# A change to a kernel

A Trainium2 kernel in Tile for eight cores. Each change is traced through the code before it is run; then its result is given, and at the end why.

## The inputs

From the reference program:

~~~python
D_MODEL = 1024
BATCH = 1
SEQ = 256
DEPTH = 2
EPS = 1e-6
PLE_DIM = 256
N_BRANCHES = 4
CONV_CH = 512
CONV_K = 31
SSM_HEADS = 8
SSM_HEAD_DIM = 64
SSM_INNER = SSM_HEADS * SSM_HEAD_DIM
SSM_GROUPS = 2
SSM_STATE = 64
SSM_CONV = 5
SSM_CONV_CH = SSM_INNER + 2 * SSM_GROUPS * SSM_STATE
SSM_CHUNK = 128
ATT_PATTERNS = ((128, 1), (512, 4), (2048, 16))
ATT_GROUPS = len(ATT_PATTERNS)
ATT_HEADS = 8
ATT_HEAD_DIM = 64
ATT_WIDTH = ATT_HEADS * ATT_HEAD_DIM
REL_BUCKETS = 32
REL_MAX_DIST = 1024
FNET_GROUPS = 4
FNET_GROUP_DIM = 128
FNET_WIDTH = FNET_GROUPS * FNET_GROUP_DIM
FFN_DIM = 2816
N_EXPERTS = 8
TOP_K = 2
EXPERT_DIM = 3584
ATT_IN_COLS = 3 * ATT_GROUPS * ATT_WIDTH
CONV_IN_COLS = 2 * CONV_CH
SSM_IN_COLS = SSM_INNER + SSM_CONV_CH + 2 * SSM_HEADS
FNET_IN_COLS = FNET_WIDTH
OFF_CONV = ATT_IN_COLS
OFF_SSM = OFF_CONV + CONV_IN_COLS
OFF_FNET = OFF_SSM + SSM_IN_COLS
IN_COLS = OFF_FNET + FNET_IN_COLS
kernel_name = 'hybrid_parallel_mixer_encoder'
~~~

The reference program's inputs, by name, type and shape, before any split over the cores:

~~~text
x: bfloat16 [1, 256, 1024]
p: bfloat16 [2, 1, 256, 256]
rel_bias: bfloat16 [32, 24]
norm_mix: bfloat16 [2, 1024]
w_in: bfloat16 [2, 1024, 7440]
conv_dw: bfloat16 [2, 31, 512]
conv_dw_b: bfloat16 [2, 512]
conv_ln_g: bfloat16 [2, 512]
conv_ln_b: bfloat16 [2, 512]
conv_out: bfloat16 [2, 512, 1024]
ssm_conv_w: bfloat16 [2, 5, 768]
ssm_conv_b: bfloat16 [2, 768]
ssm_a_log: bfloat16 [2, 2, 8]
ssm_dt_bias: bfloat16 [2, 2, 8]
ssm_d: bfloat16 [2, 8]
ssm_norm: bfloat16 [2, 512]
ssm_out: bfloat16 [2, 512, 1024]
attn_out: bfloat16 [2, 512, 1024]
fnet_out: bfloat16 [2, 512, 1024]
w_gate: bfloat16 [2, 4, 1024, 1024]
b_gate: bfloat16 [2, 4, 1024]
w_out: bfloat16 [2, 1024, 1024]
norm_ffn: bfloat16 [2, 1024]
ffn_w1: bfloat16 [1, 1024, 2816]
ffn_w3: bfloat16 [1, 1024, 2816]
ffn_w2: bfloat16 [1, 2816, 1024]
moe_router: bfloat16 [1, 1024, 8]
moe_w1: bfloat16 [1, 8, 1024, 3584]
moe_w3: bfloat16 [1, 8, 1024, 3584]
moe_w2: bfloat16 [1, 8, 3584, 1024]
ple_gate: bfloat16 [2, 1024, 1024]
ple_proj: bfloat16 [2, 256, 1024]
final_norm: bfloat16 [1024]
~~~

## The kernel

This version passes the check below. Parts that the changes do not touch are left out, as marked.

~~~python
import math
import numpy as np
import ml_dtypes
import concourse.bass as bass
from concourse import mybir
BF = mybir.dt.bfloat16
F32 = mybir.dt.float32
AF = mybir.ActivationFunctionType
OP = mybir.AluOpType
AX = mybir.AxisListType
C8 = ("core_a", "core_b", "hbm")
G = [list(range(8))]
DBG = None
OFF_CONV, OFF_SSM, OFF_FNET = 4608, 5632, 6928
EPS = 1e-6
NSLOT = 14
NTF = 8
PACE = 4
CAP = 128
WARM = {'A0': 1, 'A1': 5, 'B0': 1, 'B1': 1, 'O0': 14, 'O1': 14, 'P0': 12, 'P1': 12, 'F': 8, 'S': 11, 'M': 6, 'X': 1, 'Y': 6}
def input_shard_spec():
    return {
# ... lines 23 to 33 left out
def _bucket(rel):
    half, max_exact = 16, 8
    n = np.abs(rel)
    large = max_exact + (np.log(np.maximum(n, 1) / max_exact) / math.log(1024 / max_exact) * (half - max_exact)).astype(np.int32)
    large = np.minimum(large, half - 1)
    return np.where(rel > 0, half, 0) + np.where(n < max_exact, n, large)
def _consts():
# ... lines 41 to 74 left out
    io = np.tile(np.arange(1, 129, dtype=np.float32)[None], (128, 1))
# ... lines 76 to 78 left out
def kernel(tc, ins, outs):
    nc = tc.nc
    V, S, T, P, Y = nc.vector, nc.scalar, nc.tensor, nc.gpsimd, nc.sync
    pid = Y.partition_id()
    cst = {k: nc.inline_tensor(v, name="cst_" + k) for k, v in _consts().items()}
    fd = nc.dram_tensor("fd_scratch", [3, 512], BF)
    A_, B_ = slice(0, 64), slice(64, 128)
    with tc.sbuf_pool(name="cp", bufs=1) as cp, tc.sbuf_pool(name="wp", bufs=1) as wp, \
# ... lines 87 to 89 left out
        def uid(p):
            cnt[0] += 1
            return f"{p}{cnt[0]}"
        def ps(dt=F32):
            return pp.tile([128, 512 if dt == F32 else 1024], dt, tag="ps", name=uid("ps"))
        def tf(n=256, dt=F32):
            return tp.tile([128, n], dt, tag=f"t{n}{dt}", name=uid("t"), bufs=(NTF if n == 256 and dt == F32 else 2 if dt == F32 else 4))
        def sm(n):
            return tp.tile([128, n], F32, tag=f"sm{n}", name=uid("sm"), bufs=4)
        def dbg(name, ap):
            if DBG is not None:
                DBG(tc, name, ap)
        issued = []
        hold, pace, held = [None], [PACE], [None, 0]
        def dep(inst, on, why):
            tc.add_manual_dep(inst.ins, on.ins.name, mybir.DependencyInfo(mybir.DependencyClass.Sync, mybir.DependencyReason.DATA), reason=why)
        def wdma(**kw):
            d = Y.dma_start(**kw)
            if len(issued) >= pace[0]:
                dep(d, issued[-pace[0]], "pace")
            if hold[0] is not None:
                held[:] = [hold[0], pace[0]]
                hold[0] = None
            if held[1]:
                dep(d, held[0], "release")
                held[1] -= 1
            issued.append(d)
            return d
        def slot(name):
            return wp.tile([128, 4096], BF, tag="w", name=name, bufs=NSLOT)
        pg, ph = pid // 4, pid // 2
        SZ, SX, SB, SC, SDT = OFF_SSM, OFF_SSM + 512, OFF_SSM + 1024, OFF_SSM + 1152, OFF_SSM + 1280
        def qkv(j, g):
            return pid * 64 + (j * 3 + g) * 512
        W = [dict(), dict()]
        def load_in(l, mid=None):
            w = W[l]
            win = ins["w_in"][l].rearrange("(k p) f -> p k f", p=128)
            w["wa"] = slot(f"wa{l}")[:].rearrange("p (k f) -> p k f", k=8)
            for o, off in enumerate([qkv(0, 2), pid * 64 + OFF_CONV, qkv(1, 2), pid * 64 + OFF_CONV + 512,
                                     pid * 64 + SX, pg * 64 + SB, pid * 64 + SZ, pg * 64 + SC]):
                wdma(out=w["wa"][:, :, o * 64:o * 64 + 64], in_=win[:, :, bass.ds(off, 64)])
                if mid and o == 2:
                    mid()
            w["wx"] = wp.tile([128, 8, 130], BF, tag="wx", name=f"wx{l}", bufs=2)
            for e in range(2):
                wdma(out=w["wx"][:, :, e:e + 1], in_=win[:, :, bass.ds(pid + (SDT + 8 * e), 1)])
        def load_in_b(l):
            w = W[l]
            win = ins["w_in"][l].rearrange("(k p) f -> p k f", p=128)
            w["wb"] = slot(f"wb{l}")[:].rearrange("p (k f) -> p k f", k=8)
            for o, off in enumerate([qkv(0, 0), qkv(0, 1), qkv(1, 0), qkv(1, 1), qkv(2, 0), qkv(2, 1), qkv(2, 2)]):
                wdma(out=w["wb"][:, :, o * 64:o * 64 + 64], in_=win[:, :, bass.ds(off, 64)])
            wdma(out=w["wx"][:, :, 2:130], in_=win[:, :, bass.ds(ph * 128 + OFF_FNET, 128)])
        def load_gate(l, quarters=range(4)):
            w = W[l]
            if "gate" not in w:
                w["gate"] = slot(f"wg{l}")[:].rearrange("p (i k f) -> p i k f", i=4, k=8)
            for i in quarters:
                wdma(out=w["gate"][:, i], in_=ins["w_gate"][l, i].rearrange("(k p) f -> p k f", p=128))
        def load_rest(l):
            w = W[l]
            d = slot(f"wd{l}")[:].rearrange("p (j k f) -> p j k f", j=4, k=8)
            w["ac"], w["sf"], w["out"], w["pg"] = d[:, 0], d[:, 1], d[:, 2], d[:, 3]
            wdma(out=d[A_, 0], in_=ins["attn_out"][l].rearrange("(r p) f -> p r f", p=64))
            wdma(out=d[B_, 0], in_=ins["conv_out"][l].rearrange("(r p) f -> p r f", p=64))
            wdma(out=d[A_, 1], in_=ins["ssm_out"][l].rearrange("(r p) f -> p r f", p=64))
            wdma(out=d[B_, 1], in_=ins["fnet_out"][l].rearrange("(r p) f -> p r f", p=64))
            wdma(out=d[:, 2], in_=ins["w_out"][l].rearrange("(k p) f -> p k f", p=128))
            wdma(out=d[:, 3], in_=ins["ple_gate"][l].rearrange("(k p) f -> p k f", p=128))
            w["pp"] = wp.tile([128, 2, 128], BF, tag="wpp", name=f"wpp{l}", bufs=2)
            wdma(out=w["pp"][:], in_=ins["ple_proj"][l].rearrange("(k p) f -> p k f", p=128))
        FW = {}
        def load_ffn():
            FW["w1"] = slot("fw1")[:, 0:2816].rearrange("p (k f) -> p k f", k=8)
            FW["w3"] = slot("fw3")[:, 0:2816].rearrange("p (k f) -> p k f", k=8)
            FW["w2"] = slot("fw2")[:, 0:3072].rearrange("p (k f) -> p k f", k=3)
            for k in range(0, 8, 2):
                for n in ("w1", "w3"):
                    wdma(out=FW[n][:, k:k + 2], in_=ins["ffn_" + n][0].rearrange("(k p) f -> p k f", p=128)[:, k:k + 2])
            for j in range(3):
                n = min(128, 352 - j * 128)
                wdma(out=FW["w2"][0:n, j, :], in_=ins["ffn_w2"][0, j * 128:j * 128 + n, :])
        MW = [None] * 7
        def load_moe(piece):
            ch, part = divmod(piece, 3)
            cs_ = slice(ch * 512, (ch + 1) * 512)
            if part == 0:
                MW[ch] = []
            if part < 2:
                m = slot(f"m{piece}")[:].rearrange("p (k f) -> p k f", k=8)
                src = ins["moe_w1" if part == 0 else "moe_w3"][0, 0].rearrange("(k p) f -> p k f", p=128)
                for k in range(0, 8, 2):
                    wdma(out=m[:, k:k + 2], in_=src[:, k:k + 2, cs_])
            else:
                m = slot(f"m{piece}")[:].rearrange("p (k f) -> p k f", k=4)
                for k in range(4):
                    wdma(out=m[:, k:k + 1], in_=ins["moe_w2"][0, 0, ch * 512 + k * 128:ch * 512 + (k + 1) * 128, :].rearrange("(k p) f -> p k f", p=128))
            MW[ch].append(m)
        ET = mybir.EngineType
        order = tc.manual_schedule(engines={ET.PE, ET.Activation, ET.DVE, ET.Pool})
        order.__enter__()
        dum = cp.tile([1, 2], F32, name="dum")
        V.memset(dum[:], 1.0)
        S.activation(dum[:], dum[:], AF.Square)
        xt = ap_.tile([128, 2, 1024], BF, tag="g1", name="xt")
        for a in range(2):
            Y.dma_start(out=xt[:, a, :], in_=ins["x"][0, a * 128:(a + 1) * 128, :])
        ident = cp.tile([128, 128], BF, name="ident")
        S.dma_start(out=ident[:], in_=cst["ident"][:])
        rows = cp.tile([32, 128], BF, name="rows")
        V.memset(rows[:], 0.0)
        NM, NMO, NF, NFIN, BG = 0, 16, 17, 19, 20
        CDW, CV, SW, SBI, SNG = 0, 32, 38, 58, 62
        rowl = cp.tile([64, 128], BF, name="rowl")
        V.memset(rowl[:], 0.0)
        pk = cp.tile([128, 2880], BF, name="pk")
        S.dma_start(out=rows[NM:NM + 16], in_=ins["norm_mix"].rearrange("l (k p) -> (l k) p", p=128))
        S.dma_start(out=rowl[CDW:CDW + 30], in_=ins["conv_dw"][:, 0:30].rearrange("l (i e) c -> l i (e c)", e=2))
        S.dma_start(out=pk[:, 0:832], in_=cst["pk"][:, 0:832])
        rb = cp.tile([33, 3, 1], BF, name="rb")
        V.memset(rb[:], 1.0)
        def conv_rows():
            Y.dma_start(out=rowl[CDW + 30:CDW + 32, A_], in_=ins["conv_dw"][:, 30, :])
            for j, nm in enumerate(["conv_dw_b", "conv_ln_g", "conv_ln_b"]):
                Y.dma_start(out=rowl[CV + 2 * j:CV + 2 * j + 2, B_], in_=ins[nm][:, :])
        load_in(0, conv_rows)
        load_in_b(0)
        f32c = cp.tile([128, 257], F32, name="f32c")
        identf, iota = f32c[:, 0:128], f32c[:, 128:256]
        iotap = f32c[:, 256:257]
        oh = ap_.tile([33, 3, 512], BF, tag="g2", name="oh")
        ppid = P.partition_id()
        ppg = ppid // 4
        scr = cp.tile([1, 20], BF, name="scr")
        P.dma_start(out=scr[:, 0:4], in_=ins["ssm_dt_bias"].rearrange("l d o -> o (l d)"))
        P.dma_start(out=scr[:, 4:8], in_=ins["ssm_a_log"].rearrange("l d o -> o (l d)"))
        P.dma_start(out=scr[:, 8:10], in_=ins["ssm_d"].rearrange("l o -> o l"))
        P.dma_start(out=scr[:, 10:18], in_=cst["oh8"][bass.ds(ppid, 1), :])
        P.dma_start(out=rb[0:32], in_=ins["rel_bias"].rearrange("b (g h) -> b g h", h=8)[:, :, bass.ds(ppid, 1)])
        P.dma_start(out=oh[:], in_=cst["oh"][:])
        scw, scb = ins["ssm_conv_w"].rearrange("l k c -> (l k) c"), ins["ssm_conv_b"][:, :]
        P.dma_start(out=rowl[SW:SW + 10, A_], in_=scw[:, bass.ds(ppid * 64, 64)])
        P.dma_start(out=rowl[SW:SW + 10, B_], in_=scw[:, bass.ds(ppg * 64 + 512, 64)])
        P.dma_start(out=rowl[SW + 10:SW + 20, B_], in_=scw[:, bass.ds(ppg * 64 + 640, 64)])
        P.dma_start(out=rowl[SBI:SBI + 2, A_], in_=scb[:, bass.ds(ppid * 64, 64)])
        P.dma_start(out=rowl[SBI:SBI + 2, B_], in_=scb[:, bass.ds(ppg * 64 + 512, 64)])
        P.dma_start(out=rowl[SBI + 2:SBI + 4, B_], in_=scb[:, bass.ds(ppg * 64 + 640, 64)])
        P.dma_start(out=rowl[SNG:SNG + 2, A_], in_=ins["ssm_norm"][:, bass.ds(ppid * 64, 64)])
# ... lines 239 to 244 left out
        dcw = cp.tile([128, 128], BF, name="dcw")
        def later_loads():
            apid = S.partition_id()
            S.dma_start(out=dcw[:], in_=cst["dc"][bass.ds(apid % 2, 1)].rearrange("o p f -> (o p) f"))
            S.dma_start(out=f32c[:], in_=cst["f32"][:])
        load_gate(0)
        load_rest(0)
        xown = cp.tile([128, 2, 128], BF, name="xown")
        Y.dma_start(out=xown[:], in_=ins["x"][0].rearrange("(a p) f -> p a f", p=128)[:, :, bass.ds(pid * 128, 128)])
        pt = cp.tile([128, 2, 2, 256], BF, name="pt")
        for l in range(2):
            Y.dma_start(out=pt[:, l], in_=ins["p"][l, 0].rearrange("(a p) f -> p a f", p=128))
        wrt = cp.tile([128, 8], BF, name="wrt")
        Y.dma_start(out=wrt[:], in_=ins["moe_router"][0])
        load_ffn()
        def load_rest1():
            pace[0] = PACE
            load_gate(1, range(2, 4))
            load_rest(1)
            moe(3)
            pace[0] = 3
            moe(9)
        nextp = [0]
        def moe(n):
            for _ in range(n):
                load_moe(nextp[0])
                nextp[0] += 1
        onesb = cp.tile([128, 128], BF, name="onesb")
        V.memset(onesb[:], 1.0)
        mhalf = cp.tile([128, 2], F32, name="mhalf")
        P.memset(mhalf[:], -0.5)
        epst = cp.tile([128, 1], F32, name="epst")
        V.memset(epst[:], EPS)
        c2 = sm(2)
        for a in range(2):
            jk = ap_.tile([128, 1024], BF, tag="g3", name=uid("jk"))
            S.activation(jk[:], xt[:, a, :], AF.Square, accum_out=c2[:, a:a + 1])
        col = cp.tile([128, 128], F32, name="col")
        nmx = cp.tile([128, 16], F32, name="nmx")
# ... lines 284 to 286 left out
        hg = ap_.tile([128, 8, 256], BF, tag="hg", name="hg0")
# ... lines 288 to 297 left out
        frow = ap_.tile([1, 3, 512], BF, tag="yr", name="frow")
        H = ap_.tile([128, 3, 2, 256], BF, tag="yr", name="Hk")
        def bias_rows():
            for g in range(3):
                pf = ps()
                T.matmul(pf[0:1, :], rb[:, g, :], oh[:, g, :], start=True, stop=True)
                if g == 1:
                    S.copy(frow[:, g, :], pf[0:1, :])
                else:
                    V.tensor_copy(frow[:, g, :], pf[0:1, :])
        def bias_dma():
            for g in range(3):
                P.dma_start(out=H[:, g], in_=bass.AP(fd[:].tensor, g * 512, [[1, 128], [128, 2], [1, 256]]))
        def pview(ap):
            return ap.rearrange("p (i b r) -> p b i r", b=2, r=2)
        TB = []
        def bias_tables():
            for a in range(2):
                pT = ps()
                for kk in range(2):
                    T.matmul(pT[:, 0:256], selh[:, kk, a * 128:(a + 1) * 128], H[:, 0, kk, :], start=(kk == 0), stop=(kk == 1))
                for g in (1, 2):
                    for kk in range(2):
                        T.matmul(pT[:, 128 + g * 128:256 + g * 128].rearrange("p (i r) -> p i r", r=2), selh[:, kk, a * 128:(a + 1) * 128], pview(H[:, g, kk, :])[:, a], start=(kk == 0), stop=(kk == 1))
                t = cp.tile([128, 512], BF, name=f"TB{a}")
                S.copy(t[:], pT[:])
                TB.append(t)
        PR = []
        hs_box = []
        coll = cp.tile([128, 64], F32, name="coll")
        scf = cp.tile([128, 18], F32, name="scf")
        bgh = cp.tile([128, 8], F32, name="bgh")
        def params_pe():
            pr2 = ps(BF)
            T.transpose(pr2[:, 0:64], rowl[:, :], ident[0:64, 0:64])
            V.tensor_copy(coll[:], pr2[:, 0:64])
            psc = ps()
            T.matmul(psc[:, 0:18], onesb[0:1, :], scr[:, 0:18], start=True, stop=True)
            V.tensor_copy(scf[:], psc[:, 0:18])
        def params_late():
            pr2 = ps(BF)
            T.transpose(pr2[:, 0:32], rows[:, :], ident[0:32, 0:32])
            V.tensor_copy(col[:, 0:32], pr2[:, 0:32])
            V.tensor_scalar(bgh[:], col[:, BG:BG + 8], 0.5, None, OP.mult)
        def params1(l):
            e_ = V
            q = {"bgh": bgh[:, l * 4:l * 4 + 4], "cvb": coll[:, CV + l:CV + l + 1], "dtb": scf[:, l * 2:l * 2 + 2], "sng": coll[A_, SNG + l:SNG + l + 1]}
            dwh = cp.tile([128, 16], F32, name=f"dwh{l}")
            V.tensor_scalar(dwh[:, 0:15], coll[:, CDW + 15 * l:CDW + 15 * l + 15], 0.5, None, OP.mult)
            V.tensor_scalar(dwh[:, 15:16], coll[:, CDW + 30 + l:CDW + 31 + l], 0.5, None, OP.mult)
            cd = cp.tile([128, 16, 64], BF, name=f"cd{l}")
# ... lines 349 to 353 left out
            swb = cp.tile([128, 10], BF, name=f"swb{l}")
            V.tensor_copy(swb[:].rearrange("p (h k) -> p h k", h=2), coll[:, SW:SW + 20].rearrange("p (h l k) -> p l h k", h=2, l=2)[:, l])
            sd = cp.tile([128, 5, 192], BF, name=f"sd{l}")
# ... lines 357 to 360 left out
        def params2(l):
            q = PR[l]
            e_ = P if l == 0 else V
            an = cp.tile([128, 2], F32, name=f"an{l}")
            S.activation(an[:], scf[:, 4 + l * 2:6 + l * 2], AF.Exp)
            V.tensor_scalar(an[:], an[:], -1.0, None, OP.mult)
            hv = cp.tile([128, 4], F32, name=f"hv{l}")
            for m, c_ in enumerate((SBI, SBI + 2, CV + 2, CV + 4)):
                V.tensor_scalar(hv[:, m:m + 1], coll[:, c_ + l:c_ + l + 1], 0.5, None, OP.mult)
            dd = cp.tile([64, 64], BF, name=f"dd{l}")
            V.tensor_scalar(dd[:], id2[A_, :], scf[A_, 8 + l:9 + l], None, OP.mult)
            q["an"], q["dd"], q["hv"] = an, dd, hv
        I32 = mybir.dt.int32
        def newton(out, v):
            P.tensor_tensor(out, v, mhalf[:], OP.pow)
# ... lines 376 to 388 left out
        def rstd(c2t, n, dve=False):
            rc = sm(2)
            rsq(rc[:], c2t[:], n, dve)
            return rc
        def hilo(c, n):
            o = tp.tile([128, 2, n], BF, tag=f"hl{n}", name=uid("hl"), bufs=2)
            V.tensor_copy(o[:, 0], c)
            V.tensor_tensor(o[:, 1], c, o[:, 0], OP.subtract)
            return o
        def bcast(dst, hl, j):
            m = dst.shape[0]
            for a in range(2):
                for h in range(2):
                    T.matmul(dst[:, a * 128:(a + 1) * 128], hl[:, h, j + a:j + a + 1].broadcast_to([128, m]), ident[:], start=(h == 0), stop=(h == 1))
        def bcast_R(hl, r8=False):
            pr = ps()
            bcast(pr[:, 0:256], hl, 0)
            R = ap_.tile([128, 256], F32, tag="R", name=uid("R"), bufs=2)
            S.copy(R[:], pr[:, 0:256])
            if not r8:
                return R
            R8 = tf()
            S.mul(R8[:], pr[:, 0:256], 0.125)
            return R, R8
        def gather(items):
            with tc.collective(replica_groups=G, shared_outs=[o for o, _, _ in items], sems=len(items)) as cc:
                for (o, i, kw), sem in zip(items, cc.sems):
                    inc = cc.remote_dma_broadcast_einops(o, i, remote_sem=sem, **kw)
                    cc.wait_inc(sem, inc, acquire=[o])
        class Exchange:
            def __init__(self, *outs):
                self.cm = tc.collective(replica_groups=G, shared_outs=list(outs), sems=len(outs))
                self.cc = self.cm.__enter__()
                self.sems = list(self.cc.sems)
                self.n = 0
            def send(self, o, i, kw):
                sem = self.sems[self.n]
                self.n += 1
                inc = self.cc.remote_dma_broadcast_einops(o, i, remote_sem=sem, **kw)
                self.cc.wait_inc(sem, inc, acquire=[o])
            def close(self):
                assert self.n == len(self.sems)
                self.cm.__exit__(None, None, None)
        AG3 = dict(repeat="R p f -> S p R f")
        A2A = dict(rearrange="R p S f -> S p R f")
        def stats_of(hsl, router=False):
# ... lines 435 to 438 left out
            if router:
                hgf = tf()
                V.tensor_scalar(hgf[:], hsl[:], col[:, NF + 1:NF + 2], None, OP.mult)
                wrf = cp.tile([128, 8], F32, name="wrf")
# ... lines 443 to 450 left out
        def sum_ranks(s8):
            n = s8.shape[2]
            o = sm(n)
            V.tensor_reduce(o[:], s8[:].rearrange("p r c -> p c r"), AX.X, OP.add)
            return o
        def gather_h(hsl, gcol, tag):
# ... lines 457 to 461 left out
            hgo = ap_.tile([128, 8, 256], BF, tag=tag, name=uid("hgo"))
# ... lines 463 to 467 left out
            s8 = tp.tile([128, 8, 2], F32, tag="s82", name=uid("s8"))
            items.append((s8[:], st[:], AG3))
            gather(items)
            return hgo, sum_ranks(s8)
        def mm8(out, wt, o, n, rhs):
            for k in range(8):
                i_ = T.matmul(out, wt[:, k, o:o + n], rhs[:, k, :], start=(k == 0), stop=(k == 7))
                if k == 0:
                    f_ = i_
            return f_
        def warm(site):
            n = WARM.get(site, 0)
            if n:
                pw_ = pp.tile([128, 512], F32, tag="ps", name="wm" + site)
                for _ in range(n):
                    T.matmul(pw_[:, :], ident[:], pk[:, 64:576], start=True, stop=True)
        def phaseA(l, hg, c2):
# ... lines 485 to 487 left out
            hp = ap_.tile([128, 288], BF, tag="hp", name=uid("hp"))
            xbp = ap_.tile([128, 260], BF, tag="xbp", name=uid("xbp"))
            zcp = ap_.tile([128, 260], BF, tag="zcp", name=uid("zcp"))
            def pads():
                P.memset(hp[:, 0:16], 0.0)
                P.memset(hp[:, 268:288], 0.0)
                for t in (xbp, zcp):
                    P.memset(t[:, 0:2], 0.0)
                    P.memset(t[:, 258:260], 0.0)
# ... lines 497 to 527 left out
            dt = tp.tile([128, 2, 2], F32, tag="dt", name=uid("dt"))
# ... lines 529 to 541 left out
            qt = ap_.tile([64, 3, 256], BF, tag="qt", name=uid("qt"))
            kt = ap_.tile([64, 3, 256], BF, tag="kt", name=uid("kt"))
            def permul(dst, src, Rr):
                V.tensor_tensor(dst.rearrange("p (b i r) -> p b i r", b=2, r=2), pview(src), pview(Rr), OP.mult)
# ... lines 546 to 549 left out
            cvo = ap_.tile([128, 2, 256], BF, tag="cvo", name=uid("cvo"))
# ... lines 551 to 558 left out
            da = tp.tile([128, 2, 2], F32, tag="da", name=uid("da"))
            V.tensor_tensor(da[:], dt[:], q["an"][:].unsqueeze(1).broadcast_to([128, 2, 2]), OP.mult)
            dah = tp.tile([128, 2, 2, 2], BF, tag="dah", name=uid("dah"))
            V.tensor_copy(dah[:, 0], da[:])
            V.tensor_tensor(dah[:, 1], da[:], dah[:, 0], OP.subtract)
            ac = ap_.tile([128, 256], BF, tag="ac", name=uid("ac"))
            sf = ap_.tile([128, 256], BF, tag="sf", name=uid("sf"))
            acg = ap_.tile([128, 8, 256], BF, tag="g1", name=uid("acg"))
            sfg = ap_.tile([128, 8, 256], BF, tag="g2", name=uid("sfg"))
# ... lines 568 to 571 left out
            def ssm_conv():
                for k in range(5):
                    T.matmul(pcx[:, 0:256], sd[:, k, 0:128], xbp[:, k:k + 256], start=(k == 0), stop=(k == 4))
                for k in range(5):
                    T.matmul(pcc[B_, 0:256], sd[B_, k, 128:192], zcp[B_, k:k + 256], start=(k == 0), stop=(k == 4))
# ... lines 577 to 586 left out
            s8 = tp.tile([128, 8, 4], F32, tag="s8c", name=uid("s8c"))
            s8s = tp.tile([128, 8, 2], F32, tag="s8s", name=uid("s8s"))
            mg_ = ap_.tile([128, 2, 8, 128], BF, tag="g3", name=uid("mg"))
# ... lines 590 to 602 left out
            def silu(out, src, bh, pr):
                th, u = tf(), tf()
                S.activation(th[pr], src, AF.Tanh, scale=0.5, bias=bh)
                S.activation(u[pr], src, AF.Identity, scale=0.5, bias=bh)
                V.scalar_tensor_tensor(out, th[pr], 1.0, u[pr], OP.add, OP.mult)
            xb = ap_.tile([128, 256], BF, tag="xb", name=uid("xb"))
            cT = ap_.tile([128, 256], BF, tag="cT", name=uid("cT"))
# ... lines 610 to 622 left out
            cum = tp.tile([128, 2, 2], F32, tag="cum", name=uid("cum"))
# ... lines 624 to 629 left out
            E = tp.tile([128, 2, 384], BF, tag="E", name=uid("E"), bufs=1)
# ... lines 631 to 666 left out
            vn = ap_.tile([128, 2, 192], BF, tag="vn", name=uid("vn"))
            vq = ap_.tile([128, 2, 128], BF, tag="vq", name=uid("vq"))
# ... lines 669 to 673 left out
            mv = tp.tile([128, 2, 2], F32, tag="mv", name=uid("mv"))
# ... lines 675 to 681 left out
            for a in range(2):
                V.reciprocal(den[a][:], den[a][:])
                Dg.append(tp.tile([128, 128], BF, tag="Dg", name=uid("Dg"), bufs=2))
# ... lines 685 to 710 left out
            WT = ap_.tile([128, 2, 384], BF, tag="WT", name=uid("WT"))
# ... lines 712 to 715 left out
            xn = tp.tile([128, 2, 2, 64], BF, tag="xn", name=uid("xn"))
# ... lines 717 to 747 left out
            TH = []
            def gate_mm(i):
                pgx = ps()
                for k in range(8):
                    i_ = T.matmul(pgx[:, 0:256], w["gate"][:, i, k, :], hg[:, k, :], start=(k == 0), stop=(k == 7))
                return pgx, i_
            def gate_ev(i, pgx):
                gt = tf()
                V.tensor_tensor(gt[:], pgx[:, 0:256], R[:], OP.mult)
                th = ap_.tile([128, 256], F32, tag=f"TH{i}", name=uid("TH"))
                S.activation(th[:], gt[:], AF.Tanh, scale=0.5, bias=q["bgh"][:, i:i + 1])
                TH.append(th)
            pg0, g_ = gate_mm(0)
            if l == 0:
                hold[0] = g_
                pace[0] = 2
                load_in(1)
            pa = ps()
            for a in range(2):
                T.matmul(pa[:, a * 128:(a + 1) * 128], uf[:, a * 128:(a + 1) * 128], dcw[:], start=True, stop=True)
            fa = tf(dt=BF)
            S.copy(fa[:], pa[:, 0:256])
            V.tensor_scalar(sf[A_, :], ysm[A_, :], q["sng"], None, OP.mult)
            pfo = ps()
            for j in range(2):
                for a in range(2):
                    T.matmul(pfo[B_, 0:256], fa[:, a * 128 + j * 64:a * 128 + (j + 1) * 64], cs[:, j, a, :], start=(j == 0 and a == 0), stop=(j == 1 and a == 1))
            S.copy(sf[B_, :], pfo[B_, 0:256])
            dbg(f"fnet{l}", sf[B_, :])
# ... lines 777 to 785 left out
            gate_ev(0, pg0)
            sst = sm(2)
            V.tensor_copy(sst[:], pq[:, 0:2])
            ex.send(s8s[:], sst[:], AG3)
            gate_ev(1, pg1)
            for i in range(2, 4):
                gate_ev(i, gate_mm(i)[0])
            return acg, sfg, TH, s8s, mg, ex
        def phaseB(l, hs, acg, sfg, TH, s8s, mg, ex):
            w, q = W[l], PR[l]
# ... lines 796 to 820 left out
            if l == 0:
                hs = ap_.tile([128, 256], F32, tag="hs", name="hs0")
# ... lines 823 to 834 left out
            h2 = ap_.tile([128, 256], F32, tag="h2", name=uid("h2"))
# ... lines 836 to 838 left out
        def ple_proj(l):
            pT_ = tp.tile([128, 2, 256], BF, tag="pTt", name=uid("pTt"), bufs=1)
# ... lines 841 to 848 left out
            o = ap_.tile([128, 256], F32, tag="plep", name=uid("plep"))
            S.mul(o[:], po[:, 0:256], 0.5)
            return o
        def ple(l, h2, po_, pl, hgp, ex, gcol):
# ... lines 853 to 857 left out
            h3 = ap_.tile([128, 256], F32, tag="h3", name=uid("h3"))
# ... lines 859 to 872 left out
            h4 = ap_.tile([128, 256], F32, tag="hs", name=uid("h4"))
# ... lines 874 to 881 left out
        acg, sfg, TH, s8s, mg, ex = phaseA(0, hg, c2)
# ... lines 883 to 886 left out
        hid = ap_.tile([128, 3, 256], BF, tag="yr", name="hid")
        for j in range(3):
# ... lines 889 to 894 left out
            if j == 0:
                R = bcast_R(rhl)
# ... lines 897 to 905 left out
        rcv_ = ap_.tile([128, 2, 8, 128], BF, tag="g2", name="rcv0")
        rcv = [rcv_[:, a] for a in range(2)]
        hgp_ = ap_.tile([128, 2, 8, 128], BF, tag="g3", name="hgp0")
        hgp = [hgp_[:, a] for a in range(2)]
        hgn1 = ap_.tile([128, 8, 256], BF, tag="hg", name="hgn1")
        s8n1 = tp.tile([128, 8, 2], F32, tag="s82", name="s8n1")
        ex = Exchange(rcv[0], rcv[1], hgp[0], hgp[1], s8n1[:], hgn1[:])
        part = ap_.tile([128, 2, 8, 128], BF, tag="g1", name="part0")
# ... lines 914 to 928 left out
        wrf = cp.tile([128, 8], F32, name="wrf")
# ... lines 930 to 941 left out
        acg, sfg, TH, s8s, mg, ex = phaseA(1, hg, c2)
        h2, pl = phaseB(1, hs, acg, sfg, TH, s8s, mg, ex)
        s8 = tp.tile([128, 8, 18], F32, tag="s818", name="s8r", bufs=1)
        htg = ap_.tile([128, 8, 256], BF, tag="hg", name="htg")
        ex = Exchange(s8[:], htg[:])
# ... lines 947 to 964 left out
        lg = tp.tile([128, 2, 8], F32, tag="lg", name="lg", bufs=1)
        top = tp.tile([128, 2, 8], F32, tag="top", name="top", bufs=1)
# ... lines 967 to 969 left out
        mask = tp.tile([128, 2, 8], BF, tag="mask", name="mask", bufs=1)
        V.tensor_tensor(mask[:], lg[:], top[:, :, 1:2].broadcast_to([128, 2, 8]), OP.is_ge)
        rcm = tp.tile([128, 2], F32, tag="rcm", name="rcm", bufs=1)
# ... lines 973 to 981 left out
        posm = tp.tile([128, 2, 8], F32, tag="posm", name="posm", bufs=1)
        V.tensor_tensor(posm[:], ppos[:, 0:16].rearrange("p (a e) -> p a e", a=2), mask[:], OP.mult)
        oh8 = scf[:, 10:18].unsqueeze(1).broadcast_to([128, 2, 8])
        jk8 = tp.tile([128, 2, 8], F32, tag="jk8", name="jk8", bufs=1)
        mypos = tp.tile([128, 2], F32, tag="mypos", name="mypos", bufs=1)
        V.tensor_tensor(jk8[:], posm[:], oh8, OP.mult)
        V.tensor_reduce(mypos[:], jk8[:], AX.X, OP.add)
        Psel = tp.tile([128, 2, 128], BF, tag="Psel", name="Psel", bufs=1)
        for a in range(2):
            V.tensor_scalar(Psel[:, a, :], iota, mypos[:, a:a + 1], None, OP.is_equal)
        rhl = tp.tile([128, 2, 2], BF, tag="rhl", name="rhl", bufs=1)
        V.tensor_copy(rhl[:, 0], rcm[:])
        V.tensor_tensor(rhl[:, 1], rcm[:], rhl[:, 0], OP.subtract)
        cmx = tp.tile([128, 1], F32, tag="cmx", name="cmx", bufs=1)
        V.tensor_reduce(cmx[:], ppos[:, 16:24], AX.X, OP.max)
        cmi = tp.tile([128, 1], mybir.dt.int32, tag="cmi", name="cmi", bufs=1)
        V.tensor_copy(cmi[:], cmx[:])
        xsys = ap_.tile([128, 16, 128], BF, tag="g3", name="xsys")
        xs, ys = xsys[:, 0:8, :], xsys[:, 8:16, :]
        pxs = [ps() for _ in range(4)]
        pRs = ps()
        for k in range(8):
# ... lines 1004 to 1009 left out
            for a in range(2):
                i_ = T.matmul(pxs[k // 2][:, k % 2 * 128:(k % 2 + 1) * 128], htg[:, k, a * 128:(a + 1) * 128], Psel[:, a, :], start=(a == 0), stop=(a == 1))
                if k == 0 and a == 0:
                    hold[0] = i_
                    pace[0] = PACE
                    moe(21 - nextp[0])
        Rsel = tp.tile([128, 128], F32, tag="Rsel", name="Rsel", bufs=1)
        V.tensor_copy(Rsel[:], pRs[:, 0:128])
        for k in range(0, 8, 2):
            V.tensor_tensor(xs[:, k:k + 2, :], pxs[k // 2][:, 0:256].rearrange("p (k s) -> p k s", k=2), Rsel[:].unsqueeze(1).broadcast_to([128, 2, 128]), OP.mult)
        pmb = tp.tile([128, 2, 8], BF, tag="pmb", name="pmb", bufs=1)
        V.tensor_copy(pmb[:], posm[:])
        PTr = ap_.tile([128, 8, 256], BF, tag="g1", name="PTr")
        def selections():
            for e in range(0, 8, 2):
                pb_ = ps()
                for ee in range(2):
                    for a in range(2):
                        T.matmul(pb_[:, ee * 256 + a * 128:ee * 256 + (a + 1) * 128], pmb[:, a, e + ee:e + ee + 1].broadcast_to([128, 128]), ident[:], start=True, stop=True)
                V.tensor_scalar(PTr[:, e:e + 2, :], pb_[:, :].rearrange("p (e t) -> p e t", e=2), iotap, None, OP.is_equal)
        def expert_weights():
            myl, w8 = sm(2), tp.tile([128, 2, 4], F32, tag="w8", name="w8", bufs=1)
            V.tensor_tensor(jk8[:], lg[:], oh8, OP.mult)
            V.tensor_reduce(myl[:], jk8[:], AX.X, OP.add)
            V.tensor_tensor(w8[:, :, 0], myl[:], top[:, :, 0], OP.subtract)
            V.tensor_tensor(w8[:, :, 0], w8[:, :, 0], w8[:, :, 0], OP.min)
            V.tensor_tensor(w8[:, :, 1], top[:, :, 1], top[:, :, 0], OP.subtract)
            V.tensor_tensor(w8[:, :, 0:2], w8[:, :, 0:2], rcm[:].unsqueeze(2).broadcast_to([128, 2, 2]), OP.mult)
            S.activation(w8[:, :, 0:2], w8[:, :, 0:2], AF.Exp)
            V.tensor_scalar(w8[:, :, 1], w8[:, :, 1], 1.0, None, OP.add)
            V.reciprocal(w8[:, :, 1], w8[:, :, 1])
            V.tensor_tensor(w8[:, :, 0], w8[:, :, 0], w8[:, :, 1], OP.mult)
            whl = tp.tile([128, 2, 2], BF, tag="whl", name="whl", bufs=1)
            V.tensor_copy(whl[:, :, 0], w8[:, :, 0])
            V.tensor_tensor(whl[:, :, 1], w8[:, :, 0], whl[:, :, 0], OP.subtract)
            return whl
        def slot_weights(whl):
            pw = ps()
            for a in range(2):
                T.matmul(pw[:, 0:2], Psel[:, a, :], whl[:, a, :], start=(a == 0), stop=(a == 1))
            wsel = sm(1)
            V.tensor_reduce(wsel[:], pw[:, 0:2], AX.X, OP.add)
            return wsel
        accs = [ps() for _ in range(2)]
        hds = []
        def down(ch):
            m2 = MW[ch][2]
            for t in range(4):
                for n in range(2):
                    T.matmul(accs[n][:, :], hds[ch][:, t, :], m2[:, t, n * 512:(n + 1) * 512], start=(ch == 0 and t == 0), stop=(ch == 6 and t == 3))
        def overflow(nmax):
            with tc.If(nmax > CAP):
                fps = [ps() for _ in range(6)]
                fn = [0]
                def ps_():
                    fn[0] += 1
                    return fps[2 + fn[0] % 4]
                mypos2 = tp.tile([128, 2], F32, tag="mypos2", name="mypos2", bufs=1)
                V.tensor_scalar(mypos2[:], mypos[:], -float(CAP), None, OP.add)
                iotap2 = tp.tile([128, 1], F32, tag="iotap2", name="iotap2", bufs=1)
                V.tensor_scalar(iotap2[:], iotap, float(CAP), None, OP.add)
                Psel2 = tp.tile([128, 2, 128], BF, tag="Psel", name="Psel2", bufs=1)
# ... lines 1072 to 1079 left out
                Rsel2 = tp.tile([128, 128], F32, tag="Rsel", name="Rsel2", bufs=1)
                V.tensor_copy(Rsel2[:], pRs[:, 0:128])
                big2 = ap_.tile([128, 8, 256], BF, tag="g2", name="big2")
                xs2 = big2[:, :, 0:128]
                for k in range(8):
# ... lines 1085 to 1087 left out
                    V.tensor_tensor(xs2[:, k, :], px[:, 0:128], Rsel2[:], OP.mult)
                pw = ps_()
                for a in range(2):
                    T.matmul(pw[:, 0:2], Psel2[:, a, :], whl[:, a, :], start=(a == 0), stop=(a == 1))
                wsel2 = sm(1)
                V.tensor_reduce(wsel2[:], pw[:, 0:2], AX.X, OP.add)
                acc2 = fps[0:2]
                ow = [slot(f"ow{i}") for i in range(6)]
                for ch in range(7):
                    mm = []
                    for part, (nm, k_) in enumerate((("moe_w1", 8), ("moe_w3", 8), ("moe_w2", 4))):
                        m = ow[ch % 2 * 3 + part][:].rearrange("p (k f) -> p k f", k=k_)
                        if part < 2:
                            Y.dma_start(out=m, in_=ins[nm][0, 0].rearrange("(k p) f -> p k f", p=128)[:, :, ch * 512:(ch + 1) * 512])
                        else:
                            Y.dma_start(out=m, in_=ins[nm][0, 0, ch * 512:(ch + 1) * 512, :].rearrange("(k p) f -> p k f", p=128))
                        mm.append(m)
                    pa, pb = ps_(), ps_()
                    for t in range(4):
                        mm8(pa[:, t * 128:(t + 1) * 128], mm[0], t * 128, 128, xs2)
                    for t in range(4):
                        mm8(pb[:, t * 128:(t + 1) * 128], mm[1], t * 128, 128, xs2)
                    ft = tf(512)
                    S.activation(ft[:], pa[:, :], AF.Tanh, scale=0.5)
                    V.scalar_tensor_tensor(ft[:], ft[:], 1.0, pa[:, :], OP.add, OP.mult)
                    hd = big2[:, ch % 2 * 4:ch % 2 * 4 + 4, 128:256]
                    V.scalar_tensor_tensor(hd, ft[:].rearrange("p (t s) -> p t s", t=4), 0.5, pb[:, :].rearrange("p (t s) -> p t s", t=4), OP.mult, OP.mult)
                    for t in range(4):
                        for n in range(2):
                            T.matmul(acc2[n][:, :], hd[:, t, :], mm[2][:, t, n * 512:(n + 1) * 512], start=(ch == 0 and t == 0), stop=(ch == 6 and t == 3))
                ys2 = ys
                for n in range(2):
                    V.tensor_scalar(ys2[:, 4 * n:4 * n + 4, :], acc2[n][:, :].rearrange("p (s f) -> p s f", s=4), wsel2[:, 0:1], None, OP.mult)
                yr2 = xs
                gather([(yr2, ys2, A2A)])
                pq = fps[0]
                for e in range(8):
                    pb_ = ps_()
                    for a in range(2):
                        T.matmul(pb_[:, a * 128:(a + 1) * 128], pmb[:, a, e:e + 1].broadcast_to([128, 128]), ident[:], start=True, stop=True)
                    sel = tf(dt=BF)
                    V.tensor_scalar(sel[:], pb_[:, 0:256], iotap2[:, 0:1], None, OP.is_equal)
                    T.matmul(pq[:, 0:256], yr2[:, e, :], sel[:], start=(e == 0), stop=(e == 7))
                V.tensor_tensor(h2[:], h2[:], pq[:, 0:256], OP.add)
        warm("X")
        for ch in range(7):
            m1, m3, _ = MW[ch]
            pa, pb = ps(), ps()
            for t in range(4):
                mm8(pa[:, t * 128:(t + 1) * 128], m1, t * 128, 128, xs)
            ft = tf(512)
            S.activation(ft[:], pa[:, :], AF.Tanh, scale=0.5)
            V.scalar_tensor_tensor(ft[:], ft[:], 1.0, pa[:, :], OP.add, OP.mult)
            for t in range(4):
                mm8(pb[:, t * 128:(t + 1) * 128], m3, t * 128, 128, xs)
            hd = tp.tile([128, 4, 128], BF, tag="hd", name=uid("hd"), bufs=2)
            V.scalar_tensor_tensor(hd[:].rearrange("p t s -> p (t s)"), ft[:], 0.5, pb[:, :], OP.mult, OP.mult)
            hds.append(hd)
            if ch == 0:
                whl = expert_weights()
            if ch == 2:
                wsel = slot_weights(whl)
            if ch > 0:
                down(ch - 1)
            if ch == 4:
                selections()
            if ch == 5:
                yr = ap_.tile([128, 8, 128], BF, tag="yr", name="yr")
                ex = Exchange(yr[:])
        down(6)
        V.tensor_scalar(ys[:, 0:4, :], accs[0][:, :].rearrange("p (s f) -> p s f", s=4), wsel[:, 0:1], None, OP.mult)
        S.activation(ys[:, 4:8, :], accs[1][:, :].rearrange("p (s f) -> p s f", s=4), AF.Copy, scale=wsel[:, 0:1])
        ex.send(yr[:], ys[:], A2A)
        ex.close()
        nmax = nc.values_load(cmi[0:1, 0:1], min_val=0, max_val=256)
        overflow(nmax)
        hgp_ = ap_.tile([128, 2, 8, 128], BF, tag="g2", name="hgp1")
        hgp = [hgp_[:, a] for a in range(2)]
        fin = ap_.tile([128, 2, 8, 128], BF, tag="hg", name="fin")
        s8f = [tp.tile([128, 8, 1], F32, tag="s81", name=f"s8f{a}") for a in range(2)]
        ex = Exchange(hgp[0], hgp[1], fin[:, 0], s8f[0][:], fin[:, 1], s8f[1][:])
        po = ps()
        warm("Y")
        for r in range(8):
            T.matmul(po[:, 0:256], yr[:, r, :], PTr[:, r, :], start=(r == 0), stop=(r == 7))
        hb = tf(dt=BF)
        for a in range(2):
# ... lines 1175 to 1177 left out
        h3 = ap_.tile([128, 256], F32, tag="h3", name="h31")
# ... lines 1179 to 1183 left out
        for a in range(2):
            mm8(pg_[a][:, 0:128], W[1]["pg"], 0, 128, hgp[a])
        th, t2, hgn, h4, hn, sq = tf(), tf(), tf(), tf(), tf(dt=BF), tf(dt=BF)
        pt_, pc, st = [ps(), ps()], [ps(), ps()], [sm(1), sm(1)]
        for a in range(2):
            ha = slice(a * 128, (a + 1) * 128)
            S.activation(th[:, ha], pg_[a][:, 0:128], AF.Tanh, scale=0.5)
            V.scalar_tensor_tensor(t2[:, ha], th[:, ha], 1.0, pl[:, ha], OP.add, OP.mult)
            V.scalar_tensor_tensor(hgn[:, ha], t2[:, ha], col[:, NFIN:NFIN + 1], h3g[:, ha], OP.mult, OP.add)
            V.tensor_tensor(h4[:, ha], h3[:, ha], t2[:, ha], OP.add)
        for a in range(2):
# ... lines 1195 to 1197 left out
            S.copy(hn[:, ha], pt_[a][:, 0:128])
            ex.send(fin[:, a], hn[:, ha], AG3)
            T.matmul(pc[a][:, 0:1], sq[:, ha], onesb[:, 0:1], start=True, stop=True)
            V.tensor_copy(st[a][:], pc[a][:, 0:1])
            ex.send(s8f[a][:], st[a][:], AG3)
        ex.close()
        for a in range(2):
            c1 = sm(1)
            V.tensor_reduce(c1[:], s8f[a][:].rearrange("p r c -> p c r"), AX.X, OP.add)
            V.tensor_scalar(c1[:], c1[:], 1.0 / 1024, EPS, OP.mult, OP.add)
            P.tensor_tensor(c1[:], c1[:], mhalf[:, 0:1], OP.pow)
            ob = ap_.tile([128, 8, 128], BF, tag=("g1", "g2")[a], name=f"ob{a}")
            V.tensor_scalar(ob[:], fin[:, a], c1[:, 0:1], None, OP.mult)
            Y.dma_start(out=outs[0][0, a * 128:(a + 1) * 128, :].rearrange("p (r f) -> p r f", r=8), in_=ob[:])
        order.__exit__(None, None, None)
~~~

## The check

Each version is built for the chip and then run in the instruction-level simulator with its race detector on. The run must end, and the outputs must be finite and agree with the reference within bounds. A version can fail by a data race, a semaphore race, a deadlock, NaN or inf, wrong values, a read of memory that it has not written, or a refusal by the build. The simulator fills memory that was never written with NaN and refuses most reads of bytes that still belong to an earlier tile. Tile gives a tile its slot at its first write; tiles of one tag take their slots in the order in which the code first writes them, while other ready work may be reordered; a deadlock over slots is found when the kernel is built.

## Change 1, to the kernel above

~~~diff
--- before.py
+++ after.py
@@ -171,18 +171,22 @@
                 n = min(128, 352 - j * 128)
                 wdma(out=FW["w2"][0:n, j, :], in_=ins["ffn_w2"][0, j * 128:j * 128 + n, :])
         MW = [None] * 7
+        raw = {}
+        def moe_slot(piece):
+            raw[piece] = raw[piece - 14] if piece > 15 else slot(f"m{piece}")
+            return raw[piece]
         def load_moe(piece):
             ch, part = divmod(piece, 3)
             cs_ = slice(ch * 512, (ch + 1) * 512)
             if part == 0:
                 MW[ch] = []
             if part < 2:
-                m = slot(f"m{piece}")[:].rearrange("p (k f) -> p k f", k=8)
+                m = moe_slot(piece)[:].rearrange("p (k f) -> p k f", k=8)
                 src = ins["moe_w1" if part == 0 else "moe_w3"][0, 0].rearrange("(k p) f -> p k f", p=128)
                 for k in range(0, 8, 2):
                     wdma(out=m[:, k:k + 2], in_=src[:, k:k + 2, cs_])
             else:
-                m = slot(f"m{piece}")[:].rearrange("p (k f) -> p k f", k=4)
+                m = moe_slot(piece)[:].rearrange("p (k f) -> p k f", k=4)
                 for k in range(4):
                     wdma(out=m[:, k:k + 1], in_=ins["moe_w2"][0, 0, ch * 512 + k * 128:ch * 512 + (k + 1) * 128, :].rearrange("(k p) f -> p k f", p=128))
             MW[ch].append(m)
@@ -1012,7 +1016,7 @@
                 if k == 0 and a == 0:
                     hold[0] = i_
                     pace[0] = PACE
-                    moe(21 - nextp[0])
+                    moe(16 - nextp[0])
         Rsel = tp.tile([128, 128], F32, tag="Rsel", name="Rsel", bufs=1)
         V.tensor_copy(Rsel[:], pRs[:, 0:128])
         for k in range(0, 8, 2):
@@ -1020,9 +1024,9 @@
         pmb = tp.tile([128, 2, 8], BF, tag="pmb", name="pmb", bufs=1)
         V.tensor_copy(pmb[:], posm[:])
         PTr = ap_.tile([128, 8, 256], BF, tag="g1", name="PTr")
-        def selections():
+        def selections(pbs):
             for e in range(0, 8, 2):
-                pb_ = ps()
+                pb_ = pbs[e // 2 % 2]
                 for ee in range(2):
                     for a in range(2):
                         T.matmul(pb_[:, ee * 256 + a * 128:ee * 256 + (a + 1) * 128], pmb[:, a, e + ee:e + ee + 1].broadcast_to([128, 128]), ident[:], start=True, stop=True)
@@ -1043,20 +1047,19 @@
             V.tensor_copy(whl[:, :, 0], w8[:, :, 0])
             V.tensor_tensor(whl[:, :, 1], w8[:, :, 0], whl[:, :, 0], OP.subtract)
             return whl
-        def slot_weights(whl):
-            pw = ps()
+        wsel = tp.tile([128, 1], F32, tag="wsel", name="wsel", bufs=1)
+        def slot_weights(whl, pw):
             for a in range(2):
                 T.matmul(pw[:, 0:2], Psel[:, a, :], whl[:, a, :], start=(a == 0), stop=(a == 1))
-            wsel = sm(1)
             V.tensor_reduce(wsel[:], pw[:, 0:2], AX.X, OP.add)
-            return wsel
         accs = [ps() for _ in range(2)]
-        hds = []
+        hds = [tp.tile([128, 4, 128], BF, tag="hd", name=f"hd{i}") for i in range(2)]
+        fts = [tf(512), tf(512)]
         def down(ch):
             m2 = MW[ch][2]
             for t in range(4):
                 for n in range(2):
-                    T.matmul(accs[n][:, :], hds[ch][:, t, :], m2[:, t, n * 512:(n + 1) * 512], start=(ch == 0 and t == 0), stop=(ch == 6 and t == 3))
+                    T.matmul(accs[n][:, :], hds[ch % 2][:, t, :], m2[:, t, n * 512:(n + 1) * 512], start=(ch == 0 and t == 0), stop=(ch == 6 and t == 3))
         def overflow(nmax):
             with tc.If(nmax > CAP):
                 fps = [ps() for _ in range(6)]
@@ -1129,37 +1132,54 @@
                     V.tensor_scalar(sel[:], pb_[:, 0:256], iotap2[:, 0:1], None, OP.is_equal)
                     T.matmul(pq[:, 0:256], yr2[:, e, :], sel[:], start=(e == 0), stop=(e == 7))
                 V.tensor_tensor(h2[:], h2[:], pq[:, 0:256], OP.add)
+        def up(ch, n, pa, pb):
+            m1, m3 = MW[ch][:2]
+            def v3(t):
+                return t[:, :].rearrange("p (t s) -> p t s", t=4)[:, :, 0:n]
+            for t in range(4):
+                mm8(pa[:, t * 128:t * 128 + n], m1, t * 128, 128, xs[:, :, 0:n])
+            ft = fts[ch % 2]
+            S.activation(v3(ft), v3(pa), AF.Tanh, scale=0.5)
+            V.scalar_tensor_tensor(v3(ft), v3(ft), 1.0, v3(pa), OP.add, OP.mult)
+            for t in range(4):
+                mm8(pb[:, t * 128:t * 128 + n], m3, t * 128, 128, xs[:, :, 0:n])
+            V.scalar_tensor_tensor(hds[ch % 2][:, :, 0:n], v3(ft), 0.5, v3(pb), OP.mult, OP.mult)
+        def experts(n):
+            issued.clear()
+            fp_ = [ps() for _ in range(4)]
+            if n < 128:
+                P.memset(hds[1][:, :, n:128], 0.0)
+            for ch in range(1, 7):
+                up(ch, n, fp_[ch % 2 * 2], fp_[ch % 2 * 2 + 1])
+                if ch == 2:
+                    slot_weights(whl, fp_[2])
+                down(ch - 1)
+                if ch < 3:
+                    moe(min(3, 21 - nextp[0]))
+                if ch == 4:
+                    selections(fp_[2:4])
+            down(6)
+        nmax = nc.values_load(cmi[0:1, 0:1], min_val=0, max_val=256)
         warm("X")
-        for ch in range(7):
-            m1, m3, _ = MW[ch]
-            pa, pb = ps(), ps()
-            for t in range(4):
-                mm8(pa[:, t * 128:(t + 1) * 128], m1, t * 128, 128, xs)
-            ft = tf(512)
-            S.activation(ft[:], pa[:, :], AF.Tanh, scale=0.5)
-            V.scalar_tensor_tensor(ft[:], ft[:], 1.0, pa[:, :], OP.add, OP.mult)
-            for t in range(4):
-                mm8(pb[:, t * 128:(t + 1) * 128], m3, t * 128, 128, xs)
-            hd = tp.tile([128, 4, 128], BF, tag="hd", name=uid("hd"), bufs=2)
-            V.scalar_tensor_tensor(hd[:].rearrange("p t s -> p (t s)"), ft[:], 0.5, pb[:, :], OP.mult, OP.mult)
-            hds.append(hd)
-            if ch == 0:
-                whl = expert_weights()
-            if ch == 2:
-                wsel = slot_weights(whl)
-            if ch > 0:
-                down(ch - 1)
-            if ch == 4:
-                selections()
-            if ch == 5:
-                yr = ap_.tile([128, 8, 128], BF, tag="yr", name="yr")
-                ex = Exchange(yr[:])
-        down(6)
+        up(0, 128, ps(), ps())
+        whl = expert_weights()
+        keep = nextp[0], [list(m) if m else m for m in MW], dict(raw)
+        def restore():
+            nextp[0] = keep[0]
+            MW[:] = [list(m) if m else m for m in keep[1]]
+            raw.clear()
+            raw.update(keep[2])
+        with tc.If(nmax <= 104) as few:
+            experts(104)
+        restore()
+        with few.Else():
+            experts(128)
+        yr = ap_.tile([128, 8, 128], BF, tag="yr", name="yr")
+        ex = Exchange(yr[:])
         V.tensor_scalar(ys[:, 0:4, :], accs[0][:, :].rearrange("p (s f) -> p s f", s=4), wsel[:, 0:1], None, OP.mult)
         S.activation(ys[:, 4:8, :], accs[1][:, :].rearrange("p (s f) -> p s f", s=4), AF.Copy, scale=wsel[:, 0:1])
         ex.send(yr[:], ys[:], A2A)
         ex.close()
-        nmax = nc.values_load(cmi[0:1, 0:1], min_val=0, max_val=256)
         overflow(nmax)
         hgp_ = ap_.tile([128, 2, 8, 128], BF, tag="g2", name="hgp1")
         hgp = [hgp_[:, a] for a in range(2)]
@@ -1201,12 +1221,13 @@
             V.tensor_copy(st[a][:], pc[a][:, 0:1])
             ex.send(s8f[a][:], st[a][:], AG3)
         ex.close()
-        for a in range(2):
-            c1 = sm(1)
-            V.tensor_reduce(c1[:], s8f[a][:].rearrange("p r c -> p c r"), AX.X, OP.add)
-            V.tensor_scalar(c1[:], c1[:], 1.0 / 1024, EPS, OP.mult, OP.add)
-            P.tensor_tensor(c1[:], c1[:], mhalf[:, 0:1], OP.pow)
+        c1 = [sm(1), sm(1)]
+        for a in range(2):
+            V.tensor_reduce(c1[a][:], s8f[a][:].rearrange("p r c -> p c r"), AX.X, OP.add)
+            V.tensor_scalar(c1[a][:], c1[a][:], 1.0 / 1024, EPS, OP.mult, OP.add)
+            P.tensor_tensor(c1[a][:], c1[a][:], mhalf[:, 0:1], OP.pow)
+        for a in range(2):
             ob = ap_.tile([128, 8, 128], BF, tag=("g1", "g2")[a], name=f"ob{a}")
-            V.tensor_scalar(ob[:], fin[:, a], c1[:, 0:1], None, OP.mult)
+            V.tensor_scalar(ob[:], fin[:, a], c1[a][:, 0:1], None, OP.mult)
             Y.dma_start(out=outs[0][0, a * 128:(a + 1) * 128, :].rearrange("p (r f) -> p r f", r=8), in_=ob[:])
         order.__exit__(None, None, None)
~~~

### Trace

1. The diff, in order:
   - `moe_slot`: pieces 0 to 15 call `slot(...)` (tag "w", `NSLOT = 14`). Pieces 16 to 20 reuse the tile of piece-14 under the same handle.
   - `moe(21 - nextp[0])` becomes `moe(16 - nextp[0])`.
   - `selections(pbs)` and `slot_weights(whl, pw)` take PSUM tiles from the caller; `wsel` becomes its own tile.
   - `hds` and `fts` become fixed pairs (tags "hd" and the 512-wide F32 tag); `down` indexes `ch % 2`.
   - `up` and `experts(n)` are new. `nmax` is read earlier. Chunk 0 runs outside a branch and chunks 1 to 6 inside `tc.If(nmax <= 104)` / `Else`. `restore()` resets the Python state between the branches.
   - `yr` and its Exchange move after the branch.
   - `c1` becomes two `sm(1)` tiles.

2. Which bytes do pieces 16 to 20 overwrite? The mapping is 16→2, 17→3, 18→4, 19→5, 20→6. Piece 2 is chunk 0's w2, 3/4/5 are chunk 1's w1/w3/w2, and 6 is chunk 2's w1. In the loop at ch=1, `up(1)` reads 3 and 4 and `down(0)` reads 2, then `moe(3)` writes 16, 17, 18. At ch=2, `up(2)` reads 6 and 7 and `down(1)` reads 5, then `moe(min(3, 21 - 19))` writes 19 and 20. Every overwrite follows the last read in program order, on a handle that Tile tracks, so the contents are right. Chunk 5 uses 15, 16, 17 and chunk 6 uses 18, 19, 20, all loaded by the end of ch=2.

3. Do both branches load the same pieces? `keep` is taken with `nextp[0] = 16`, with `MW[5]` holding piece 15 only and `raw` holding 0 to 15. `restore()` puts copies back, so the Else branch again appends 16 to 20. `issued.clear()` drops pace edges that would cross the branch boundary. `held[1]` is set to 4 at `hold[0] = i_`, and the pieces loaded before the branch have four wdma each, so it is 0 by then. That closes.

4. Tag "w" against slots. Each call of `slot` ahead of the branch makes one tile: wa0, wb0, wg0, wd0, fw1, fw3, fw2, wa1, wb1, wg1, wd1, then m0 to m15. How many can be live together when m15 is first written?
   - Layer 0's tiles and the FFN's are last read before the expert part. wa1, wb1 and wg1 serve `phaseA(1)`. All ten are free by then.
   - wd1 is not free: `w["pg"] = d[:, 3]` is a part of wd1, and `mm8(pg_[a][:, 0:128], W[1]["pg"], 0, 128, hgp[a])` reads it after `overflow`. Nothing printed rebinds `W[1]["pg"]`; some lines of the kernel are left out and are not guessed at.
   - So 14 - 1 = 13 slots serve expert pieces.

5. The expert pieces are then placed by hand. m0 to m12 fill the 13 slots. `load_rest1` asks for `moe(3)` and `moe(9)`, i.e. m0 to m11, and the later `moe(16 - 12)` asks for m12, m13, m14 and m15. m12 takes the thirteenth slot. m13 needs one expert tile released, m14 a second, m15 a third.

6. Which expert tiles are released before the branch? Chunk 0's `up(0, 128, ps(), ps())` runs outside and is the last reader of m0 and m1, so they are released and m13 and m14 get slots. m2 is read by `down(0)`, which is inside `experts`; beyond that, piece 16 writes the same tile and `up(5)` reads it. m3 to m6 are likewise kept alive by pieces 17 to 20, to chunk 6. m7 is read by `up(2)`, m8 by `down(2)`, m9 onward later, all inside the branch. So exactly two releases are available before the branch, and three are needed.

7. Can m15 be written later, within the branch? Its four `wdma` calls are traced by `moe(16 - nextp[0])` in the `for k in range(8)` loop, before the `tc.If`. A conditional block is scheduled as one discrete unit whose instructions do not mix with those outside. Inside it, `up(5)` reads m15 through `MW[5][0]`. So the block depends on m15's DMA, and m15's DMA needs a slot whose release depends on instructions of that same block (or on the late wd1 read). That is a cycle. The passing code had no such cycle: with chunks unrolled outside any branch, `down(0)` could release m2 before m15's load.

8. Does the offset 14 agree with a different count? `piece - 14` and `piece > 15` fit a picture in which all 14 slots hold m0 to m13, and m14 and m15 take the slots of m0 and m1. That picture has no place for wd1, so it is short by one slot, which matches step 6.

9. Remaining places, PSUM first. Tag "ps": before the branch `pxs`, `pRs`, the warm tile and the two tiles of `up(0)` drain. Inside, `accs` (2) and `fp_` (4) are live, six tiles; the pool's buffer count is on left-out lines, though `overflow` already holds six. At ch=2 `slot_weights(whl, fp_[2])` writes after `up(2)` used `fp_[0]` and `fp_[1]`; at ch=4 `selections(fp_[2:4])` falls between odd chunks, so no live sum is overwritten.

10. Columns 104 to 127 with n=104: `up` writes only `0:n` of `hds`, while `down` reads all 128. `hds[0]` was fully written by `up(0, 128, ...)`; `hds[1]` gets `P.memset(hds[1][:, :, n:128], 0.0)`, SBUF from Pool, which is legal. No unwritten byte is read.

11. Other moves. `hds` leaves its `bufs=2` to the pool's default, on a left-out line, so that cannot be judged. `wsel` is written in both branches before its read. `cmi` is written well before the moved `values_load`. `c1` takes two of the four "sm1" buffers, after `st`'s two; `pow` on Pool reads SBUF only. `yr` is still allocated before its send. Each of these but the default `bufs` of `hds` closes on the printed lines.

12. Weighing: the aliasing and branch state hold up, and no data fault was found. The slot count for tag "w" does not: m15 needs a third release before the branch, and only m0 and m1 give one, because wd1 stays held to the end. That is certain on every schedule and is met while building, ahead of anything at run time. The forecast is a deadlock over slots, found at the build.

Verdict before the run: it deadlocks (chance of passing: 8 in 100).

### Result

The version deadlocked.

~~~text
concourse.bass_interp.DeadlockException: Deadlock detected!
Tile m15_1995 (needed by I-1996, InstDMACopy from kernel.py::107) is waiting for a slot of tag 'w' of pool 'wp' (bufs=14); all of that tag's slots are held by m10_1345, m11_1350, m12_1898, m13_1985, m14_1990, m2_1305, m3_1310, m4_1315, m5_1320, m6_1325, m7_1330, m8_1335, m9_1340, wd1_1286.
If the tiles on a line above must be live at the same time, raise bufs= for their tag or give some of them another tag.
Core 0, ins I-2135, BassTileConditionalBlock from kernel.py::1172 deadlocked waiting for instruction I-1999, InstDMACopy from kernel.py::107 to complete in instruction I-2135
Core 0, ins I-2135, BassTileConditionalBlock from kernel.py::1172 deadlocked waiting for instruction I-1996, InstDMACopy from kernel.py::107 to complete in instruction I-2135
Core 0, ins I-3148, InstRemoteDMABroadcastHostgenTriggerAnt from kernel.py::425 deadlocked waiting for instruction I-2135, BassTileConditionalBlock from kernel.py::1172 to start in instruction I-3148
Core 0, ins I-3149, InstRegisterAlu from kernel.py::425 deadlocked waiting for instruction I-3148, InstRemoteDMABroadcastHostgenTriggerAnt from kernel.py::425 to start in instruction I-3149
Core 0, ins I-3150, InstTensorScalarPtr from kernel.py::1179 deadlocked waiting for instruction I-2640, InstMatmult from kernel.py::1062 to complete in instruction I-3150
Core 0, ins I-3150, InstTensorScalarPtr from kernel.py::1179 deadlocked waiting for instruction I-2802, InstTensorReduce from kernel.py::1054 to complete in instruction I-3150
Core 0, ins I-3150, InstTensorScalarPtr from kernel.py::1179 deadlocked waiting for instruction I-2297, InstTensorReduce from kernel.py::1054 to complete in instru
~~~

## Trying a fix

Steps 4 to 8 found this fault: the message's holders are wd1 plus m2 to m14, fourteen tiles, so m15 lacks a slot before block I-2135, which waits for I-1996 and I-1999. Only fifteen pieces fit ahead of the branch; reuse must start at piece 15.

~~~diff
--- before.py
+++ after.py
@@ -174,5 +174,5 @@
         raw = {}
         def moe_slot(piece):
-            raw[piece] = raw[piece - 14] if piece > 15 else slot(f"m{piece}")
+            raw[piece] = raw[piece - 13] if piece > 14 else slot(f"m{piece}")
             return raw[piece]
         def load_moe(piece):
@@ -1017,5 +1017,5 @@
                     hold[0] = i_
                     pace[0] = PACE
-                    moe(16 - nextp[0])
+                    moe(15 - nextp[0])
         Rsel = tp.tile([128, 128], F32, tag="Rsel", name="Rsel", bufs=1)
         V.tensor_copy(Rsel[:], pRs[:, 0:128])
~~~

Pieces 15, 16, 17 now overwrite 2, 3, 4 after `up(1)` and `down(0)`; 18, 19, 20 overwrite 5, 6, 7 after `up(2)` and `down(1)`. m13 and m14 need just the slots of m0 and m1. `restore()` repeats the same loads. The remaining risk is a fault the deadlock hid inside the arms, such as the PSUM slots that both arms' `fp_` tiles need. Chance of passing: 77 in 100.

The patched version passed the check.

The run confirms that the slots suffice once reuse starts at piece 15, and that the PSUM tiles of both arms fit. It does not show which arm ran, and the patched version was not run on a chip. The patch cures the fault and adds no order that the reuse does not need. Piece 15 now loads inside each arm, after `down(0)`; both arms and the narrow chunks stay.

## Why change 1 failed

A tile whose last read lies inside a conditional block frees no slot for a load that the block itself waits for, since the block is scheduled as one unit. Before the change the chunks ran outside any conditional, so `down(0)` could release m2 before m15 had to be placed, although m15's load was traced ahead of the chunk loop there too.

On a chip. The build stops while the instructions are being ordered, so no program exists and nothing reaches a chip.

The trace in hindsight. The forecast was right. Steps 4 to 7 decided it: `wd1` held, 13 slots left, two releases against three needed. The holder list agrees with these counts.

Step 5 is likely false in "the later `moe(16 - 12)` asks for m12, m13, m14 and m15". Neighbouring pieces stand five ids apart (m13_1985, m14_1990, m15_1995), but m12_1898 stands 87 before m13_1985, so a call on left-out lines likely loaded m12 earlier. The printed call then asked for `16 - 13`, three pieces. The need for three releases is unchanged.

Steps 9 and 11 left open the PSUM pool's buffer count and the default `bufs` of `hds`. The patched version passes with those lines unchanged, so both suffice. No second fault showed.

To carry over. When unrolled work moves into a `tc.If`, count, for each tag, the tiles written before the branch against the tag's slots plus the releases that come before it; a tile whose last read is inside the block frees nothing for a load that the block itself needs.
